# A change to a kernel

A Trainium2 kernel in Tile. Each change is traced through the code before it is run; then its result is given, and at the end why.

## The inputs

From the reference program:

~~~python
D_MODEL = 1024
BATCH = 1
SEQ = 2048
DEPTH = 1
D_INNER = D_MODEL
M_WIDTH = D_INNER // 2
M_HEADS = 4
M_HEAD_DIM = M_WIDTH // M_HEADS
H_WIDTH = D_INNER - M_WIDTH
H_GROUPS = 8
HYENA_ORDER = 2
N_DIR = 2
CHUNK = 128
FILTER_EMB = 33
FILTER_HIDDEN = 64
N_SIN = 3
DECAY_TARGET = 1e-2
FAST_DECAY_PCT = 0.3
SLOW_DECAY_PCT = 1.5
D_FF = 4 * D_MODEL
N_GATE = 2 * N_DIR * M_HEADS
EPS = 1e-6
OFF_MQ = 0
OFF_MK = OFF_MQ + M_WIDTH
OFF_HV = OFF_MK + M_WIDTH
OFF_HX1 = OFF_HV + H_WIDTH
OFF_HX2 = OFF_HX1 + H_WIDTH
N_CONV = OFF_HX2 + H_WIDTH
OFF_MV = N_CONV
OFF_MO = OFF_MV + M_WIDTH
OFF_GATE = OFF_MO + M_WIDTH
N_IN = OFF_GATE + N_GATE
kernel_name = "hybrid_mlstm_hyena_sandwich_block"
_drawn_inputs = setup_inputs
def setup_inputs(seed: int = 0) -> dict:
    key = jax.random.key(seed)
    ks = jax.random.split(key, 32)
    f32 = jnp.float32
    nrm = lambda k, shape, scale: jax.random.normal(k, shape, f32) * scale
    gain = lambda k, n: 1.0 + 0.05 * jax.random.normal(k, (n,), f32)
    i_bias = nrm(ks[6], (M_HEADS,), 0.1)
    f_bias = jnp.linspace(3.0, 6.0, M_HEADS, dtype=f32) + nrm(ks[7], (M_HEADS,), 0.1)
    i_bias_b = nrm(ks[8], (M_HEADS,), 0.1)
    f_bias_b = jnp.linspace(3.0, 6.0, M_HEADS, dtype=f32) + nrm(ks[9], (M_HEADS,), 0.1)
    return {
        "x": jax.random.normal(ks[0], (BATCH, SEQ, D_MODEL), f32),
        "norm_mix_pre": gain(ks[1], D_MODEL),
        "norm_mix_post": gain(ks[2], D_MODEL),
        "norm_mlp_pre": gain(ks[3], D_MODEL),
        "norm_mlp_post": gain(ks[4], D_MODEL),
        "w_in": nrm(ks[5], (D_MODEL, N_IN), D_MODEL ** -0.5),
        "b_gates": jnp.concatenate([i_bias, f_bias, i_bias_b, f_bias_b]),
        "conv_w": nrm(ks[10], (3, N_CONV), 3 ** -0.5),
        "conv_b": nrm(ks[11], (N_CONV,), 0.02),
        "mlstm_norm_w": gain(ks[12], M_WIDTH),
        "hyena_norm_w": gain(ks[13], H_WIDTH),
        "filt_w1": nrm(ks[14], (FILTER_EMB, FILTER_HIDDEN), FILTER_EMB ** -0.5),
        "filt_b1": nrm(ks[15], (FILTER_HIDDEN,), 0.02),
        "filt_w2": nrm(ks[16], (FILTER_HIDDEN, FILTER_HIDDEN), FILTER_HIDDEN ** -0.5),
        "filt_b2": nrm(ks[17], (FILTER_HIDDEN,), 0.02),
        "filt_w3": nrm(ks[18], (FILTER_HIDDEN, FILTER_HIDDEN), FILTER_HIDDEN ** -0.5),
        "filt_b3": nrm(ks[19], (FILTER_HIDDEN,), 0.02),
        "filt_w4": nrm(ks[20], (FILTER_HIDDEN, N_DIR * HYENA_ORDER * H_WIDTH), FILTER_HIDDEN ** -0.5),
        "filt_freq": 1.0 + 0.05 * jax.random.normal(ks[21], (N_SIN, FILTER_HIDDEN), f32),
        "filt_bias": nrm(ks[22], (HYENA_ORDER, H_WIDTH), 0.1),
        "w_out": nrm(ks[23], (D_INNER, D_MODEL), D_INNER ** -0.5),
        "w_mlp_in": nrm(ks[24], (D_MODEL, D_FF), D_MODEL ** -0.5),
        "w_mlp_out": nrm(ks[25], (D_FF, D_MODEL), D_FF ** -0.5),
    }
def setup_inputs(seed=0):
    import zlib
    import numpy as np
    out = dict(_drawn_inputs(seed))
    spreads = {}
    factors = {'filt_bias': 3.608}
    for name, (base, spread) in spreads.items():
        noise = np.random.default_rng([zlib.crc32(name.encode()), seed]).standard_normal(out[name].shape)
        drawn = base * np.exp(spread * noise) if base else spread * noise
        out[name] = __import__('jax').numpy.asarray(drawn.astype(out[name].dtype))
    for name, factor in factors.items():
        out[name] = (out[name] * factor).astype(out[name].dtype)
    return out
~~~

## The kernel

This version passes the check below. Parts that the changes do not touch are left out, as marked.

~~~python
import math
from contextlib import ExitStack
import numpy as np
import concourse.bass as bass
from concourse import mybir
F32 = mybir.dt.float32
F32R = mybir.dt.float32r
AF = mybir.ActivationFunctionType
ALU = mybir.AluOpType
AX = mybir.AxisListType
PSUM = bass.MemoryType.PSUM
DRAM = bass.MemoryType.DRAM
S = 2048
D = 1024
# ... lines 15 to 33 left out
    tp = 2.0 * np.pi
# ... lines 35 to 44 left out
    s1i = np.zeros((128, 2, 128))
# ... lines 46 to 53 left out
        s1i[q, 0, q] = wre.T / 4096
        s1i[q, 1, q] = wim.T / 4096
# ... lines 56 to 105 left out
    pos = np.arange(S, dtype=f32)[:, None]
# ... lines 107 to 117 left out
    pa, pb = p % 64, p // 64
    out["c_t"] = np.ascontiguousarray(-np.stack([tn[64 * pa + 2 * g + pb] for g in range(32)], axis=1))
    return out
class Builder:
    def __init__(self, nc, tc, io, out):
        self.nc, self.tc, self.io, self.out = nc, tc, io, out
        self.pe, self.dve, self.act, self.pool = nc.tensor, nc.vector, nc.scalar, nc.gpsimd
    def mm3(self, ps, w, x, first, last):
        pe = self.pe
        if not isinstance(x, tuple):
            pe.matmul(ps, w, x, start=first, stop=last)
            return
        pe.matmul(ps, w[1], x[0], start=first, stop=False)
        pe.matmul(ps, w[0], x[1], start=False, stop=False)
        pe.matmul(ps, w[0], x[0], start=False, stop=last)
    def split(self, hi, lo, src, eng_lo=None, eng_hi=None):
        eng_hi = eng_hi or self.act
        if eng_hi is self.act:
            self.act.copy(hi, src)
        else:
            eng_hi.tensor_copy(hi, src)
        (eng_lo or self.dve).tensor_tensor(lo, src, hi.bitcast(F32), ALU.subtract)
    def operand(self, wk, src, name, bufs, eng_lo=None, eng_hi=None, tags=None):
        if name not in SPLIT:
            return src
        tags = tags or ("hi" + name, "lo" + name)
        hi, lo = (wk.tile(list(src.shape), F32R, tag=t, name=t, bufs=n) for t, n in zip(tags, bufs))
        self.split(hi, lo, src, eng_lo, eng_hi)
        return hi, lo
    def stage_const(self, wk, name, src, shape, bufs):
        parts = name in SPLIT
        t = wk.tile(shape + [256 if parts else 128], F32R if parts else F32, tag="c" + name, name="c" + name, bufs=bufs)
        if parts:
            self.pool.dma_start(t, src)
        else:
            self.load(t, src)
        return t
    @staticmethod
    def pick(name, c):
        return (c[:, 0:128], c[:, 128:256]) if name in SPLIT else c
    @staticmethod
    def skew(n, lag, early, late, cost=1.0):
# ... lines 160 to 167 left out
    def weave(*parts):
        live = [[g, n, 0.0] for g, n in parts]
        while live:
            p = min(live, key=lambda q: q[2] / q[1])
            try:
                p[2] += next(p[0])
            except StopIteration:
                live.remove(p)
    def load(self, out, in_):
        self.nc.sync.dma_start(out, in_)
    def store(self, out, in_):
        self.nc.scalar.dma_start(out, in_)
    def rstd(self, pool, ss, n, w, tag):
        sd = pool.tile([128, w], F32, tag=tag + "_sd", name=tag + "_sd")
        self.act.activation(sd, ss, AF.Sqrt, scale=1.0 / n, bias=self.eps)
        r = pool.tile([128, w], F32, tag=tag + "_r", name=tag + "_r")
        self.dve.reciprocal(r, sd)
        return r
    def build(self):
        tc, nc = self.tc, self.nc
        with ExitStack() as c:
            cp = c.enter_context(tc.tile_pool(name="cp", bufs=1))
            dr = c.enter_context(tc.tile_pool(name="dr", bufs=1, space=DRAM))
            self.cp = cp
            self.eps = cp.tile([128, 1], F32, name="eps")
            nc.vector.memset(self.eps, EPS)
            self.eye = cp.tile([128, 128], F32, name="eye")
# ... lines 195 to 212 left out
            hp = hs.enter_context(tc.tile_pool(name="hp", bufs=1))
            self.hn = [[hp.tile([128, 8, 512], F32R, name=f"hn{b}{e}") for e in range(2)] for b in range(4)]
            with ExitStack() as c2:
                self.pw = pj.enter_context(tc.tile_pool(name="pwk", bufs=2))
                self.pp = pj.enter_context(tc.tile_pool(name="pps", bufs=4, space=PSUM))
                fk, fw, fp = (c2.enter_context(tc.tile_pool(name="kp", bufs=1, side="right")),
                              c2.enter_context(tc.tile_pool(name="kwk", bufs=2, side="right")),
                              c2.enter_context(tc.tile_pool(name="kps", bufs=2, space=PSUM, side="right")))
                conv = self.convolved(range(8, 20))
                with ExitStack() as c3:
                    self.weave((self.normalise(c3, conv), 45), (self.filter_net(fk, fw, fp), 35))
                fm = (c2.enter_context(tc.tile_pool(name="kmp", bufs=1, side="right")),
# ... lines 225 to 244 stand in the diff
            yield cost
            if i == 29:
                next(values)
        gen = self.gates()
        for i, cost in enumerate(values):
            yield cost
            if i >= 16 and i % 2 == 0:
# ... lines 252 to 260 stand in the diff
        w1 = kp.tile([66, 128], F32, name="w1")
        w23 = kp.tile([128, 2, 128], F32, name="w23")
        pool.memset(w1, 0.0)
        pool.memset(w23, 0.0)
        bf = kp.tile([128, 6], F32, name="bf")
        for i in range(2):
            o = 64 * i
            self.load(w1[33 * i:33 * i + 33, o:o + 64], io["filt_w1"])
# ... lines 269 to 275 left out
        for n in range(3):
            w = w1 if n == 0 else w23[:, n - 1, :]
            for q in range(4):
                cs = slice(q * 512, q * 512 + 512)
                rows = 66 if n == 0 else 128
# ... lines 281 to 284 left out
                yv = wk.tile([128, 512], F32, tag="kt", name="yv", bufs=3)
# ... lines 286 to 293 left out
        io, hid = self.io, self.hid
# ... lines 295 to 334 left out
                kt = wk.tile([128, 512], F32, tag="kt", name="kt", bufs=3)
# ... lines 336 to 355 left out
        io = self.io
        dve, act, pool = self.dve, self.act, self.pool
        wk, ps = pools
# ... lines 359 to 362 left out
            rd = wk.tile([128, 2, 512], F32, tag="rd", name="krd")
# ... lines 364 to 382 left out
    def norm_tile(self, wk, xt, wb, tag, bufs=2):
        ss = wk.tile([128, 1], F32, tag=tag + "ss", name="ss")
        xn = wk.tile([128, D], F32, tag=tag + "xn", name="xn", bufs=bufs)
        self.act.activation(xn, xt, AF.Square, accum_out=ss)
# ... lines 387 to 389 left out
    def transpose_split(self, ps, xn, hi, lo, c0, tag="tp", bufs=2):
        for half in range(2):
            pt = ps.tile([128, 512], F32, tag=tag, name="ptp", bufs=bufs).rearrange("p (q c) -> p q c", q=4)
            for q in range(4):
                k = 4 * half + q
                self.pe.transpose(pt[:, q, :], xn[:, 128 * k:128 * k + 128], self.eye)
            ho = hi[:, 4 * half:4 * half + 4, c0:c0 + 128]
            self.act.copy(ho, pt)
            self.dve.tensor_tensor(lo[:, 4 * half:4 * half + 4, c0:c0 + 128], pt, ho.bitcast(F32), ALU.subtract)
    def normalise(self, c, conv):
        tc, io = self.tc, self.io
        act, dve = self.act, self.dve
        wk = c.enter_context(tc.tile_pool(name="nwk", bufs=2))
        wb = wk.tile([128, D], F32, tag="wb", name="wb", bufs=1)
        xs = {}
        def fetch(t):
            xs[t] = wk.tile([128, D], F32, tag="xt", name="xt", bufs=4)
            self.load(xs[t], io["x"][0, 128 * t:128 * t + 128, :])
# ... lines 408 to 419 left out
                ss = wk.tile([128, 2], F32, tag="ss", name="ss")
                for i in range(2):
                    junk = wk.tile([128, D], F32, tag="junk", name="junk", bufs=1)
# ... lines 423 to 437 left out
        def fetch(q):
            raw = self.pw.tile([128, 520], F32, tag="wf", name="wf")[:, 0:nk * n].rearrange("p (k c) -> p k c", k=nk)
            self.load(raw, wv[:, nk * q:nk * q + nk, c0:c0 + n])
            return raw
        def chunk(raw):
            w = [self.pw.tile([128, 520], F32R, tag=f"w{e}", name=f"w{e}", bufs=4)[:, 0:nk * n]
                 .rearrange("p (k c) -> p k c", k=nk) for e in range(2)]
            self.split(w[0], w[1], raw)
            return w
# ... lines 447 to 454 left out
        io, wk, hn, cw = self.io, self.pw, self.hn, self.cw
# ... lines 456 to 510 left out
    def values_project(self):
        wk, act, dve, N = self.pw, self.act, self.dve, 260
        raws, chunks = {}, {}
        def fetch(g, q):
            raws[g, q] = self.in_weights(2560 + N * g, N)[0](q)
        def chunk(g, q):
            chunks[g, q] = self.in_weights(2560 + N * g, N)[1](raws.pop((g, q)))
        bg = self.cp_bg
        self.load(bg, self.io["b_gates"].partition_broadcast(128))
        fetch(3, 0)
        fetch(3, 1)
        yield 0.0
        self.gtile = wk.tile([128, 512], F32, tag="yc", name="gtile")
        self.gin = self.gtile[:, 0:256].rearrange("p (k c) -> p k c", k=2)
        chunk(3, 0)
        fetch(3, 2)
        chunk(3, 1)
# ... lines 528 to 534 stand in the diff
                for k in range(8):
                    self.mm3(pt, self.hn_tile(t, k), self.row_block(w, k), k == 0, k == 7)
# ... lines 537 to 543 left out
                self.store(self.vo[128 * t:128 * t + 128, N * g:N * g + n], st[:, 0:n])
                if g == 3:
                    for d in range(2):
                        c0 = 8 * d
# ... lines 548 to 563 stand in the diff
        pe, dve, act = self.pe, self.dve, self.act
        st_d = dt([128, 2], "st_d")
# ... lines 566 to 571 left out
        st, ms, sr, mr, gm, dc = self.small
# ... lines 573 to 584 left out
        act.activation(e, e, AF.Exp, scale=-1.0)
# ... lines 586 to 612 left out
        tmp, quant = rc, (r, e, u, l1)
        dve.tensor_scalar(mt, cm, ms[:, 0:1], None, ALU.max)
        act.activation(e, mt, AF.Exp, scale=-1.0, bias=ms[:, 0:1])
        dve.tensor_tensor(tmp, bc, mt, ALU.add)
        act.activation(u, tmp, AF.Exp, scale=-1.0)
        dve.tensor_tensor(gm, bc[:, 127:128], ms[:, 1:2], ALU.subtract)
        act.activation(l1, r, AF.Exp, bias=gm)
        dve.tensor_scalar(l1, l1, KSCALE, None, ALU.mult)
        act.activation(dc, gm, AF.Exp, bias=ms[:, 0:1])
# ... lines 622 to 631 left out
        pt = bank()
# ... lines 633 to 636 left out
        yield
        pt = bank()[:, 0, :]
        pe.matmul(pt[:, 0:64], rev, cm[:, 64:128], start=True, stop=True)
        dve.tensor_copy(cm[:, 64:128], pt[:, 0:64])
        yield
        pt = bank()[:, 0, :]
        pe.transpose(pt, cm, self.eye)
# ... lines 644 to 664 stand in the diff
                self.weights(*divmod(ready, 4))
                ready += 1
            steps = [s for s in (2 * ch - 12, 2 * ch - 11) if h < 3 and 0 <= s < 15]
            if n < 64:
                if steps:
                    self.state_step(h + 1, steps[0])
# ... lines 671 to 691 stand in the diff
        if "v" in which:
            v = m["v"] = wk.tile([128, 16, 129], F32, tag="v", name="v")
            self.load(v[:, :, 0:128], self.vo[:, 128 * h:128 * h + 128].rearrange("(c p) d -> p c d", p=128))
            self.pool.memset(v[:, :, 128:129], 1.0)
        if "q" in which:
# ... lines 697 to 704 stand in the diff
        m["kt", g] = wk.tile([128, 4, 128], F32, tag="ktr", name="ktr", bufs=4)
        self.act.copy(m["kt", g], pt)
    def state_step(self, h, step):
        m, wk, pool = self.mh[h], self.mwk, self.pool
        if step == 0:
            m["st"] = [wk.tile([128, 16, 129], F32, tag=f"st{d}", name=f"st{d}") for d in range(2)]
            pool.memset(m["st"][0][:, 0, :], 0.0)
# ... lines 712 to 718 stand in the diff
        if step == 0:
            weighted(0, 0)
            weighted(1, 3)
# ... lines 722 to 728 stand in the diff
                           start=True, stop=True)
        for d in range(2):
            ch = step if d == 0 else 15 - step
            col = 64 * d + 16 * h + step
            nxt = ch + 1 if d == 0 else ch - 1
            self.dve.scalar_tensor_tensor(sts[d][:, nxt, :], sts[d][:, ch, :], self.decay[:, col:col + 1], pv[:, d, :],
                                          ALU.mult, ALU.add)
    def weights(self, h, g):
        m, wk, pool = self.mh[h], self.mwk, self.pool
        mv = self.mrow.rearrange("(d r) t -> d r t", d=2)
        mb = m["mb", g] = wk.tile([128, 2, 4, 128], F32, tag="mb", name="mb", bufs=3)
# ... lines 740 to 746 stand in the diff
    def scores(self, h, ch):
        m, wk, ps, pe, act = self.mh[h], self.mwk, self.mps, self.pe, self.act
# ... lines 749 to 759 stand in the diff
        for d in range(2):
            col = 64 * d + 16 * h + ch
            act.activation(bs[:, d, :], pb[:, d, :], AF.Copy, scale=self.qt[:, 1, col:col + 1])
        for d in range(2):
            col = 64 * d + 16 * h + ch
            act.activation(mb[:, d, i, :], mb[:, d, i, :], AF.Exp, scale=-1.0, bias=self.qt[:, 0, col:col + 1])
        if i == 3:
            pm = m["pm", g] = wk.tile([128, 2, 4, 128], F32, tag="pm", name="pm")
            self.dve.scalar_tensor_tensor(pm, pS.unsqueeze(1).to_broadcast([128, 2, 4, 128]), KSCALE, mb,
                                          ALU.mult, ALU.mult)
    def values(self, h, ch):
# ... lines 771 to 788 stand in the diff
        ss = m["ss"]
        def denominators():
            ex = self.qt[:, 2, :].rearrange("p (d r) -> p r d", d=2)[:, 16 * h + 4 * g:16 * h + 4 * g + 4, :]
            nd = num[:, :, :, 128]
            dve.scalar_tensor_tensor(den, nd, -1.0, nd, ALU.mult, ALU.max)
            dve.tensor_tensor(den, den, ex, ALU.max)
            dve.reciprocal(den, den)
        def quotients():
            dve.tensor_tensor(nv, nv, den.unsqueeze(3).to_broadcast([128, 4, 2, 128]), ALU.mult)
        def gated():
            pool.tensor_tensor(hs, num[:, :, 0, 0:128], num[:, :, 1, 0:128], ALU.add)
            pool.tensor_tensor(hs, hs, m["o", g], ALU.mult)
        def squares():
            act.activation(sq, hs, AF.Square)
# ... lines 803 to 809 stand in the diff
                                   m["r"][:, c:c + 4].unsqueeze(2).to_broadcast([128, 4, 128]), ALU.mult)
        def stored():
            self.store(self.ym[:, 128 * h:128 * h + 128].rearrange("(c p) d -> p c d", p=128), ht)
# ... lines 813 to 815 left out
        self.later += [(self.now + t, f) for t, f in enumerate(work) if f]
    def hyena(self, pools):
        nc, io, tc, dt = self.nc, self.io, self.tc, self.dt
        pe, dve, act, pool = self.pe, self.dve, self.act, self.pool
        wk, ps = pools
        d1 = [dt([32, 128, 512], f"d1{o}") for o in range(2)]
        d2 = [dt([32, 128, 512], f"d2{o}") for o in range(2)]
        s1 = self.stage_const(wk, "s1", io["c_s1"], [128, 2], 1)
        s1i = self.stage_const(wk, "s1i", io["c_s1i"], [128, 2], 1)
        def bank(name):
            return ps.tile([128, 512], F32, tag="h", name=name)
        def pair(tag, bufs=2):
# ... lines 828 to 837 left out
        def fetch(h):
            ut = wk.tile([128, 512], F32, tag="us", name="ut")
            self.load(ut, self.vp[0][h])
            return self.operand(wk, ut, "s1", (2, 2), eng_lo=pool)
        yield from self.skew(16, 1, fetch, lambda h, u: first(0, h, u), 1.7)
        yield 6.0
        for o in range(2):
# ... lines 845 to 883 left out
            def gate(h):
                rd = pair("rd")
                self.load(rd, d2[o][2 * h:2 * h + 2].rearrange("r p c -> p r c"))
                xg = wk.tile([128, 512], F32, tag="us", name="xg")
                self.load(xg, self.vp[1][h])
                py = bank("py")
                for r in range(2):
                    x = self.operand(wk, rd[:, r, :], "s1i", (2, 2))
                    self.mm3(py, self.pick("s1i", s1i[:, r]), x, r == 0, r == 1)
                zt = wk.tile([128, 512], F32, tag="zz", name="zt", bufs=4)
                dve.tensor_tensor(zt, py, xg, ALU.mult)
                return self.operand(wk, zt, "s1", (2, 2), eng_lo=pool)
            yield from self.skew(16, 2, gate, lambda h, u: first(1, h, u), 3.4)
            yield 6.0
# ... lines 898 to 904 stand in the diff
        r = self.rstd(wk, s1, D, 1, tag)
        for e in range(2):
            cs = slice(512 * e, 512 * e + 512)
            self.dve.scalar_tensor_tensor(tmp[e], src[e], r, wb[:, cs], ALU.mult, ALU.mult)
            self.pool.tensor_tensor(res[:, cs], tmp[e], res[:, cs], ALU.add)
# ... lines 910 to 1003 stand in the diff
            def up(fc, hm, between):
# ... lines 1005 to 1014 stand in the diff
                               for e in range(2)])
                    self.split(w2[f][0], w2[f][1], wf, eng_lo=pool)
                    gh.append(wk.tile([128, 1024], F32R, tag=f"gh{f}", name="gh", bufs=1 + (f == 0)))
# ... lines 1018 to 1024 stand in the diff
                        rl = wk.tile([128, 512], F32, tag="rl", name="rl")
                        act.activation(rl, pt, AF.Relu)
                        dve.tensor_tensor(rl, rl, rl, ALU.mult)
                        self.split(gh[f][:, cs], gl[f][:, cs], rl)
                        between(2 * f + b)
                return gh, gl, w2
            def down(fc, t, g, acc):
                gh, gl, w2 = g
                ts = slice(128 * t, 128 * t + 128)
                for e in range(2):
                    cs = slice(512 * e, 512 * e + 512)
                    po = ps.tile([128, 512], F32, tag="mo", name="mo", bufs=3)
# ... lines 1037 to 1043 left out
            def finish(h, acc):
                xt = wk.tile([128, D], F32, tag="xt", name="xr", bufs=3)
                self.load(xt, self.x1[h])
                parts = (acc[:, 0, :], acc[:, 1, :])
                self.post(wk, parts, wb2, parts, xt, "fo")
                for b, dst in enumerate(self.rows(self.out[0], h)):
                    self.store(dst, xt[32 * b:32 * b + 32, :])
            def rescale(h):
                xt = wk.tile([128, D], F32, tag="xt", name="xt", bufs=3)
# ... lines 1053 to 1057 left out
            for half in range(2):
                acc = None
                for fc in range(n):
                    g = up(fc, hm, lambda i: [finish(t, old[t]) for t in (2 * i, 2 * i + 1)] if fc == 0 and half else None)
                    if fc == 0:
                        acc = [wp.tile([128, 2, 512], F32, tag=f"acc{t}", name=f"acc{t}") for t in range(8)]
                    if fc == n - 1 and half == 0:
                        hm = self.hm_tiles(hp)
                        xn = rescale(8)
# ... lines 1067 to 1073 stand in the diff
                    for t in range(8):
                        down(fc, t, g, acc)
                        if fc == n - 1:
                            finish(8 + t, acc[t])
    def hm_tiles(self, hp):
        return [[hp.tile([128, 8, 512], F32R, tag=f"hm{b}{e}", name=f"hm{b}{e}") for e in range(2)] for b in range(2)]
_INS = ["x", "norm_mix_pre", "norm_mix_post", "norm_mlp_pre", "norm_mlp_post", "w_in", "b_gates", "conv_w", "conv_b",
        "mlstm_norm_w", "hyena_norm_w", "filt_w1", "filt_b1", "filt_w2", "filt_b2", "filt_w3", "filt_b3", "filt_w4",
        "filt_freq", "filt_bias", "w_out", "w_mlp_in", "w_mlp_out"]
def kernel(**inputs):
# ... lines 1084 to 1087 left out
    arrays, io = {}, {}
    host = {n: np.ascontiguousarray(inputs[n]) for n in _INS}
    host.update(host_constants())
    for name, a in host.items():
        full = f"in_{name}_dram"
        arrays[full] = a
        io[name] = nc.dram_tensor(full, a.shape, mybir.dt.from_np(a.dtype), kind="ExternalInput").ap()
# ... lines 1095 to 1099 left out
~~~

## The check

Each version is built for the chip and then run in the instruction-level simulator with its race detector on. The run must end, and the outputs must be finite and agree with the reference within bounds. A version can fail by a data race, a semaphore race, a deadlock, NaN or inf, wrong values, a read of memory that it has not written, or a refusal by the build. The simulator fills memory that was never written with NaN and refuses most reads of bytes that still belong to an earlier tile. Tile gives a tile its slot at its first write; tiles of one tag take their slots in the order in which the code first writes them, while other ready work may be reordered; a deadlock over slots is found when the kernel is built.

## Change 1, to the kernel above

~~~diff
--- before.py
+++ after.py
@@ -225,20 +225,36 @@
                       c2.enter_context(tc.tile_pool(name="kmw", bufs=2, side="right")),
                       c2.enter_context(tc.tile_pool(name="kmps", bufs=1, space=PSUM, side="right")))
                 self.weave((conv, 250), (self.filters(fw, fm, fp), 125))
-            with ExitStack() as c2:
-                hyp = (c2.enter_context(tc.tile_pool(name="hwk", bufs=2, side="right")),
-                       c2.enter_context(tc.tile_pool(name="hps", bufs=3, space=PSUM, side="right")))
-                self.weave((self.project_rest(), 357), (self.long_conv(hyp), 310))
+            hy, early, late, ms = (c.enter_context(ExitStack()) for _ in range(4))
+            hyp = (hy.enter_context(tc.tile_pool(name="hwk", bufs=2, side="right")),
+                   hy.enter_context(tc.tile_pool(name="hps", bufs=3, space=PSUM, side="right")))
+            self.weave((self.project_rest(), 357), (self.long_conv(hyp, hy, early), 330))
             pj.close()
             hs.close()
-            with ExitStack() as c2:
-                for _ in self.mlstm(c2):
-                    pass
-            hp = c.enter_context(tc.tile_pool(name="hmp", bufs=1))
+            self.mtail = late.enter_context(tc.tile_pool(name="mtail", bufs=2, side="right"))
+            self.mwk = ms.enter_context(tc.tile_pool(name="mwk", bufs=2))
+            self.mps = ms.enter_context(tc.tile_pool(name="mps", bufs=5, space=PSUM))
+            rest = self.mlstm()
+            ms.close()
+            self.mpk.close()
+            oc = ExitStack()
+            out = self.out_proj(oc)
+            next(out)
+            rest()
+            late.close()
+            early.close()
+            hp = c.enter_context(tc.tile_pool(name="hmp", bufs=1, side="right"))
+            self.hmp = hp
             self.r1 = hp.tile([128, 16], F32, name="r1")
-            hm = self.hm_tiles(hp)
-            self.out_proj(hm)
-            self.mlp(hp, hm)
+            self.wb1 = hp.tile([128, D], F32, name="wb1")
+            self.load(self.wb1, self.io["norm_mlp_pre"].partition_broadcast(128))
+            self.hm = self.hm_tiles(hp)
+            self.w1p = c.enter_context(tc.tile_pool(name="w1p", bufs=2, side="right"))
+            self.h1p = c.enter_context(tc.tile_pool(name="h1p", bufs=2, space=PSUM, side="right"))
+            for _ in out:
+                pass
+            oc.close()
+            self.mlp()
     def project_rest(self):
         values = self.values_project()
         for i, cost in enumerate(self.convolved(range(8))):
@@ -252,9 +268,19 @@
                 next(gen, None)
         for _ in gen:
             pass
-    def long_conv(self, pools):
+    def long_conv(self, pools, hy, early):
         yield from self.spectra(pools)
         yield from self.hyena(pools)
+        hy.close()
+        self.mearly = early.enter_context(self.tc.tile_pool(name="mearly", bufs=1, side="right"))
+        self.mpk = early.enter_context(ExitStack())
+        self.mps0 = self.mpk.enter_context(self.tc.tile_pool(name="mps0", bufs=1, space=PSUM, side="right"))
+        self.mh = [{} for _ in range(4)]
+        self.head_loads(0, "kvq")
+        yield 4.0
+        for g in (0, 3, 1, 2):
+            self.turned(0, g)
+            yield 1.0
     def filter_net(self, kp, wk, ps):
         io = self.io
         pe, dve, act, pool = self.pe, self.dve, self.act, self.pool
@@ -528,7 +554,8 @@
         fetch(3, 3)
         chunk(3, 2)
         chunk(3, 3)
-        for g in (3, 2, 1, 0):
+        nxt = {3: 0, 0: 1, 1: 2}
+        for g in (3, 0, 1, 2):
             w = [chunks.pop((g, q)) for q in range(4)]
             for t in range(16):
                 pt = self.pp.tile([128, 512], F32, tag="pp", name="pt")[:, 0:N]
@@ -548,16 +575,16 @@
                         dve.tensor_tensor(self.gin[:, :, 64 * d + (15 - t if d else t):64 * d + 64:16],
                                           pt[:, n + c0:n + c0 + 8].rearrange("p (k h) -> p k h", k=2),
                                           bg[:, c0:c0 + 8].rearrange("p (k h) -> p k h", k=2), ALU.add)
-                if g > 0:
+                if g in nxt:
                     if t in (4, 10):
-                        fetch(g - 1, t // 10)
+                        fetch(nxt[g], t // 10)
                     if t == 15:
-                        chunk(g - 1, 0)
-                        fetch(g - 1, 2)
-                        chunk(g - 1, 1)
-                        fetch(g - 1, 3)
-                        chunk(g - 1, 2)
-                        chunk(g - 1, 3)
+                        chunk(nxt[g], 0)
+                        fetch(nxt[g], 2)
+                        chunk(nxt[g], 1)
+                        fetch(nxt[g], 3)
+                        chunk(nxt[g], 2)
+                        chunk(nxt[g], 3)
                 yield 2.7
     def gates(self):
         io, dt = self.io, self.dt
@@ -644,21 +671,14 @@
         dve.tensor_copy(mt, pt)
         self.store(self.mrow, mt)
         yield
-    def mlstm(self, c):
-        wk = self.mwk = c.enter_context(self.tc.tile_pool(name="mwk", bufs=2))
-        self.mps = c.enter_context(self.tc.tile_pool(name="mps", bufs=1, space=PSUM))
-        self.mh = [{} for _ in range(4)]
+    def mlstm(self):
         LAG = 5
-        self.head_loads(0, "kvq")
-        self.head_loads(1, "kq")
-        for g in (0, 1, 2, 3):
-            self.turned(0, g)
+        self.head_loads(1, "kvq")
         for step in range(15):
             self.state_step(0, step)
-            yield 0.6
         ready = 0
         self.later = []
-        for n in range(64 + LAG + 10):
+        for n in range(64 + LAG):
             self.now = n
             h, ch = divmod(n, 16)
             while ready < 16 and ready <= (n + 6) // 4:
@@ -671,21 +691,28 @@
                 self.scores(h, ch)
                 if h < 3 and 2 <= ch < 6:
                     self.turned(h + 1, (0, 3, 1, 2)[ch - 2])
-                if ch == 15 and h < 2:
-                    self.head_loads(h + 2, "kq")
-            if LAG <= n < 64 + LAG:
+            if LAG <= n:
                 self.values(*divmod(n - LAG, 16))
             if len(steps) > 1:
                 self.state_step(h + 1, steps[1])
-            if n % 16 == LAG and h < 3:
-                self.head_loads(h + 1, "v")
-            for t, f in self.later:
-                if t <= n:
-                    f()
-            self.later = [w for w in self.later if w[0] > n]
-            yield 1.6 if n < 64 + LAG else 0.5
+            if n == 8:
+                self.head_loads(2, "kvq")
+            if n == 32:
+                self.head_loads(3, "kq")
+            if n == 32 + LAG:
+                self.head_loads(3, "v")
+            self.issue(n)
+        def rest():
+            for n in range(64 + LAG, 64 + LAG + 10):
+                self.issue(n)
+        return rest
+    def issue(self, n):
+        for t, f in self.later:
+            if t <= n:
+                f()
+        self.later = [w for w in self.later if w[0] > n]
     def head_loads(self, h, which):
-        wk, m = self.mwk, self.mh[h]
+        wk, m = self.mwk if h else self.mearly, self.mh[h]
         if "k" in which:
             m["k"] = wk.tile([128, S], F32, tag="k", name="k")
             self.load(m["k"], self.qk[1][h])
@@ -697,8 +724,8 @@
             m["q"] = wk.tile([128, S], F32, tag="q", name="q")
             self.load(m["q"], self.qk[0][h])
     def turned(self, h, g):
-        m, wk = self.mh[h], self.mwk
-        pt = self.mps.tile([128, 512], F32, tag="m", name="ptk", bufs=6).rearrange("p (c e) -> p c e", c=4)
+        m, wk = self.mh[h], self.mearly
+        pt = self.mps0.tile([128, 512], F32, tag="kt", name="ptk").rearrange("p (c e) -> p c e", c=4)
         for i in range(4):
             cc = (4 * g + i) * 128
             self.pe.transpose(pt[:, i, :], m["k"][:, cc:cc + 128], self.eye)
@@ -712,7 +739,7 @@
             pool.memset(m["st"][1][:, 15, :], 0.0)
         v, sts = m["v"], m["st"]
         def weighted(d, g):
-            m["vw", d, g] = wk.tile([128, 4, 129], F32, tag=f"vw{d}", name=f"vw{d}", bufs=2)
+            m["vw", d, g] = self.mearly.tile([128, 4, 129], F32, tag=f"vw{d}", name=f"vw{d}", bufs=2)
             c0 = 64 * d + 16 * h + 4 * g
             pool.tensor_tensor(m["vw", d, g], v[:, 4 * g:4 * g + 4, :],
                                self.qt[:, 3, c0:c0 + 4].unsqueeze(2).to_broadcast([128, 4, 129]), ALU.mult)
@@ -722,7 +749,7 @@
         if step % 4 == 0 and step < 12:
             weighted(0, step // 4 + 1)
             weighted(1, 2 - step // 4)
-        pv = self.mps.tile([128, 512], F32, tag="m", name="pv", bufs=6)[:, 0:258].rearrange("p (d e) -> p d e", d=2)
+        pv = self.mps.tile([128, 512], F32, tag="m", name="pv")[:, 0:258].rearrange("p (d e) -> p d e", d=2)
         for d in range(2):
             ch = step if d == 0 else 15 - step
             self.pe.matmul(pv[:, d, :], m["kt", ch // 4][:, ch % 4, :], m["vw", d, ch // 4][:, ch % 4, :],
@@ -740,7 +767,7 @@
         for d in range(2):
             r0 = 16 * h + 4 * g
             self.load(mb[:, d], mv[d, r0:r0 + 4, :].partition_broadcast(128))
-        o = m["o", g] = wk.tile([128, 4, 128], F32, tag="o", name="o", bufs=3)
+        o = m["o", g] = self.mtail.tile([128, 4, 128], F32, tag="o", name="o", bufs=3)
         self.load(o, self.vo[512 * g:512 * g + 512, 512 + 128 * h:640 + 128 * h].rearrange("(c p) d -> p c d", p=128))
         pool.affine_select(mb[:, 0], mb[:, 0], [[0, 4], [1, 128]], ALU.is_ge, BIG, base=0, channel_multiplier=-1)
         pool.affine_select(mb[:, 1], mb[:, 1], [[0, 4], [-1, 128]], ALU.is_ge, BIG, base=0, channel_multiplier=1)
@@ -749,11 +776,11 @@
         g, i = divmod(ch, 4)
         q, k, sts = m["q"], m["k"], m["st"]
         if i == 0:
-            m["S"] = ps.tile([128, 4, 128], F32, tag="s", name="pS", bufs=2)
+            m["S"] = self.mps0.tile([128, 4, 128], F32, tag="s", name="pS", bufs=2)
         mb, pS = m["mb", g], m["S"]
         cs = slice(128 * ch, 128 * ch + 128)
         pe.matmul(pS[:, i, :], k[:, cs], q[:, cs], start=True, stop=True)
-        pb = ps.tile([128, 512], F32, tag="m", name="pb", bufs=6)[:, 0:258].rearrange("p (d e) -> p d e", d=2)
+        pb = ps.tile([128, 512], F32, tag="m", name="pb")[:, 0:258].rearrange("p (d e) -> p d e", d=2)
         bs = m["bs", ch] = wk.tile([128, 2, 129], F32, tag="bs", name="bs", bufs=7)
         for d in range(2):
             pe.matmul(pb[:, d, :], q[:, cs], sts[d][:, ch, :], start=True, stop=True)
@@ -771,18 +798,18 @@
         m, wk, ps, pe, act, dve, pool = self.mh[h], self.mwk, self.mps, self.pe, self.act, self.dve, self.pool
         g, i = divmod(ch, 4)
         if ch == 0:
-            m["ht"] = wk.tile([128, 16, 128], F32, tag="ht", name="ht")
-            m["ss"] = wk.tile([128, 16], F32, tag="ss", name="ss")
+            m["ht"] = self.mtail.tile([128, 16, 128], F32, tag="ht", name="ht")
+            m["ss"] = self.mtail.tile([128, 16], F32, tag="ss", name="ss")
         if i == 0:
-            m["num"] = wk.tile([128, 4, 2, 129], F32, tag="num", name="num")
+            m["num"] = self.mtail.tile([128, 4, 2, 129], F32, tag="num", name="num")
         num, pm, ht = m["num"], m["pm", g], m["ht"]
-        pa = ps.tile([128, 512], F32, tag="m", name="pa", bufs=6)[:, 0:258].rearrange("p (d e) -> p d e", d=2)
+        pa = ps.tile([128, 512], F32, tag="m", name="pa")[:, 0:258].rearrange("p (d e) -> p d e", d=2)
         for d in range(2):
             pe.matmul(pa[:, d, :], pm[:, d, i, :], m["v"][:, ch, :], start=True, stop=True)
         dve.tensor_tensor(num[:, i], pa, m["bs", ch], ALU.add)
         if i < 3:
             return
-        den = wk.tile([128, 4, 2], F32, tag="den", name="den")
+        den = self.mtail.tile([128, 4, 2], F32, tag="den", name="den")
         hs = ht[:, 4 * g:4 * g + 4, :]
         nv = num[:, :, :, 0:128]
         sq = num[:, 0:2].rearrange("p c d e -> p (c d e)")[:, 0:512]
@@ -803,7 +830,7 @@
         def sums():
             dve.tensor_reduce(ss[:, 4 * g:4 * g + 4], sq.rearrange("p (c e) -> p c e", c=4), AX.X, ALU.add)
         def roots():
-            m["r"] = self.rstd(wk, ss, 128, 16, "mr")
+            m["r"] = self.rstd(self.mtail, ss, 128, 16, "mr")
         def scaled():
             for c in range(0, 16, 4):
                 pool.tensor_tensor(ht[:, c:c + 4, :], ht[:, c:c + 4, :],
@@ -898,7 +925,7 @@
     def post(self, wk, src, wb, tmp, res, tag):
         ss = wk.tile([128, 2], F32, tag=tag + "ss", name="pss")
         for e in range(2):
-            junk = wk.tile([128, 512], F32, tag="junk2", name="junk2", bufs=1)
+            junk = wk.tile([128, 512], F32, tag="junk", name="junk", bufs=1) if tmp[e] is src[e] else tmp[e]
             self.act.activation(junk, src[e], AF.Square, accum_out=ss[:, e:e + 1])
         s1 = wk.tile([128, 1], F32, tag=tag + "s1", name="ps1")
         self.dve.tensor_tensor(s1, ss[:, 0:1], ss[:, 1:2], ALU.add)
@@ -910,94 +937,123 @@
     def rows(self, ap, h):
         v = ap.rearrange("(a h b) c -> h b a c", a=32, h=16)
         return [v[h, b] for b in range(4)]
-    def out_proj(self, hm):
+    def out_proj(self, c):
+        tc, io = self.tc, self.io
+        pe, dve, act, pool = self.pe, self.dve, self.act, self.pool
+        wp = c.enter_context(tc.tile_pool(name="owp", bufs=1))
+        wk = c.enter_context(tc.tile_pool(name="owk", bufs=2))
+        ps = c.enter_context(tc.tile_pool(name="ops", bufs=2, space=PSUM))
+        s1i = self.stage_const(wp, "s1i", io["c_s1i"], [128, 2], 1)
+        wo = [wp.tile([128, 8, D], F32R, name=f"wo{e}") for e in range(2)]
+        wb = wp.tile([128, D], F32, name="wbo")
+        ss1 = wp.tile([128, 16], F32, name="ss1")
+        yw = wp.tile([128, 8], F32, name="yw")
+        for i, n in enumerate(("mlstm_norm_w", "hyena_norm_w")):
+            self.load(yw[:, 4 * i:4 * i + 4], io[n].rearrange("(k p) -> p k", p=128))
+        def scratch(name):
+            return wk.tile([128, D], F32, tag="x1", name=name, bufs=3)
+        def weight(k):
+            wf = scratch("wf")
+            self.load(wf, io["w_out"][128 * k:128 * k + 128, :])
+            act.activation(wo[0][:, k, :], wf, AF.Copy, scale=yw[:, k:k + 1])
+            dve.scalar_tensor_tensor(wo[1][:, k, :], wf, yw[:, k:k + 1], wo[0][:, k, :].bitcast(F32),
+                                     ALU.mult, ALU.subtract)
+        def gate(h):
+            rd = scratch("rd").rearrange("p (r c) -> p r c", r=2)
+            self.load(rd, self.d2[2 * h:2 * h + 2].rearrange("r p c -> p r c"))
+            xg = wk.tile([128, 512], F32, tag="xg", name="xg", bufs=1)
+            self.load(xg, self.vp[2][h])
+            zt = wk.tile([128, 512], F32, tag="yz", name="yz")
+            py = ps.tile([128, 512], F32, tag="tp", name="py")
+            for r in range(2):
+                x = self.operand(wk, rd[:, r, :], "s1i", (2, 2))
+                self.mm3(py, self.pick("s1i", s1i[:, r]), x, r == 0, r == 1)
+            dve.tensor_tensor(zt, py, xg, ALU.mult)
+            act.activation(xg, zt, AF.Square)
+            ss = wk.tile([128, 8], F32, tag="hss", name="hss")
+            dve.tensor_reduce(ss, xg.rearrange("p (g c) -> p g c", c=64), AX.X, ALU.add)
+            rr = self.rstd(wk, ss, 64, 8, "hr")
+            zg = zt.rearrange("p (g c) -> p g c", c=64)
+            pool.tensor_tensor(zg, zg, rr.unsqueeze(2).to_broadcast([128, 8, 64]), ALU.mult)
+            return zt
+        def turned(src, tag):
+            y = [wk.tile([128, 4, 128], F32R, tag=f"{tag}{e}", name=f"{tag}{e}") for e in range(2)]
+            pt = ps.tile([128, 512], F32, tag="tp", name="ptp").rearrange("p (q c) -> p q c", q=4)
+            for q in range(4):
+                pe.transpose(pt[:, q, :], src[:, 128 * q:128 * q + 128], self.eye)
+            self.split(y[0], y[1], pt)
+            return y
+        def mixed(h):
+            yt = wk.tile([128, 512], F32, tag="ym", name="ymt")
+            for b, src in enumerate(self.rows(self.ym, h)):
+                self.load(yt[32 * b:32 * b + 32, :], src)
+            return turned(yt, "yhm")
+        def part(po, y, k0):
+            for e in range(2):
+                cs = slice(512 * e, 512 * e + 512)
+                for k in range(4):
+                    self.mm3(po[e], (y[0][:, k, :], y[1][:, k, :]), (wo[0][:, k0 + k, cs], wo[1][:, k0 + k, cs]),
+                             k0 == 4 and k == 0, k0 == 0 and k == 3)
+        def banks():
+            return [ps.tile([128, 512], F32, tag=f"po{e}", name=f"po{e}") for e in range(2)]
+        def finish(h, po):
+            xt = wk.tile([128, D], F32, tag="xt", name="xt")
+            for b, src in enumerate(self.rows(io["x"][0], h)):
+                self.load(xt[32 * b:32 * b + 32, :], src)
+            x1 = scratch("x1")
+            self.post(wk, po, wb, (x1[:, 0:512], x1[:, 512:1024]), xt, "po")
+            self.store(self.x1[h], xt)
+            act.activation(x1, xt, AF.Square, accum_out=ss1[:, h:h + 1])
+            act.activation(ss1[:, h:h + 1], ss1[:, h:h + 1], AF.Sqrt, scale=1.0 / D, bias=self.eps)
+            dve.reciprocal(self.r1[:, h:h + 1], ss1[:, h:h + 1])
+            if h < 8:
+                dve.scalar_tensor_tensor(x1, xt, self.r1[:, h:h + 1], self.wb1, ALU.mult, ALU.mult)
+                return x1
+        zs, pos = {}, {}
+        zs[0] = gate(0)
+        for k in (4, 5, 6, 7):
+            weight(k)
+        zs[1] = gate(1)
+        self.load(wb, io["norm_mix_post"].partition_broadcast(128))
+        pos[0] = banks()
+        part(pos[0], turned(zs.pop(0), "yhz"), 4)
+        for k in range(4):
+            weight(k)
+        yield
+        ym = {0: mixed(0)}
+        yz, xns = {}, {}
+        for i in range(18):
+            if i + 2 < 16:
+                zs[i + 2] = gate(i + 2)
+            if i + 1 < 16:
+                yz[i + 1] = turned(zs.pop(i + 1), "yhz")
+                ym[i + 1] = mixed(i + 1)
+            if i < 16:
+                if i > 0:
+                    pos[i] = banks()
+                    part(pos[i], yz.pop(i), 4)
+                part(pos[i], ym.pop(i), 0)
+                xns[i] = finish(i, pos.pop(i))
+            if 2 <= i and i - 2 < 8:
+                self.transpose_split(ps, xns.pop(i - 2), *self.hm[(i - 2) // 4], 128 * ((i - 2) % 4))
+            if i == 13:
+                wf = scratch("wf1").rearrange("p (k f) -> p k f", k=8)
+                self.load(wf, self.io["w_mlp_in"].rearrange("(k p) f -> p k f", p=128)[:, :, 0:128])
+                self.w1_first = self.mlp_weights(wf)
+            yield
+    def mlp_weights(self, wf):
+        w1 = [self.w1p.tile([128, 8, 128], F32R, tag=f"w1{e}", name=f"w1{e}") for e in range(2)]
+        self.split(w1[0], w1[1], wf, eng_lo=self.pool)
+        return w1
+    def mlp(self):
         tc, nc, io = self.tc, self.nc, self.io
-        pe, dve, act, pool = self.pe, self.dve, self.act, self.pool
-        with ExitStack() as c:
-            wp = c.enter_context(tc.tile_pool(name="owp", bufs=1))
-            wk = c.enter_context(tc.tile_pool(name="owk", bufs=2))
-            ps = c.enter_context(tc.tile_pool(name="ops", bufs=2, space=PSUM))
-            s1i = self.stage_const(wp, "s1i", io["c_s1i"], [128, 2], 1)
-            wo = [wp.tile([128, 8, D], F32R, name=f"wo{e}") for e in range(2)]
-            wb = wp.tile([128, D], F32, name="wbo")
-            self.load(wb, io["norm_mix_post"].partition_broadcast(128))
-            wb1 = wp.tile([128, D], F32, name="wbm")
-            self.load(wb1, io["norm_mlp_pre"].partition_broadcast(128))
-            ss1 = wp.tile([128, 16], F32, name="ss1")
-            yw = wp.tile([128, 8], F32, name="yw")
-            for i, n in enumerate(("mlstm_norm_w", "hyena_norm_w")):
-                self.load(yw[:, 4 * i:4 * i + 4], io[n].rearrange("(k p) -> p k", p=128))
-            def weight(k):
-                wf = wk.tile([128, D], F32, tag="x1", name="wf")
-                self.load(wf, io["w_out"][128 * k:128 * k + 128, :])
-                act.activation(wo[0][:, k, :], wf, AF.Copy, scale=yw[:, k:k + 1])
-                dve.scalar_tensor_tensor(wo[1][:, k, :], wf, yw[:, k:k + 1], wo[0][:, k, :].bitcast(F32),
-                                         ALU.mult, ALU.subtract)
-            def gate(h):
-                rd = wk.tile([128, 2, 512], F32, tag="rd", name="rd")
-                self.load(rd, self.d2[2 * h:2 * h + 2].rearrange("r p c -> p r c"))
-                xg = wk.tile([128, 512], F32, tag="xg", name="xg")
-                self.load(xg, self.vp[2][h])
-                yt = wk.tile([128, D], F32, tag="yt", name="yt", bufs=3)
-                for b, src in enumerate(self.rows(self.ym, h)):
-                    self.load(yt[32 * b:32 * b + 32, 0:512], src)
-                py = ps.tile([128, 512], F32, tag="py", name="py", bufs=1)
-                for r in range(2):
-                    x = self.operand(wk, rd[:, r, :], "s1i", (2, 2))
-                    self.mm3(py, self.pick("s1i", s1i[:, r]), x, r == 0, r == 1)
-                zt = yt[:, 512:1024]
-                dve.tensor_tensor(zt, py, xg, ALU.mult)
-                act.activation(xg, zt, AF.Square)
-                ss = wk.tile([128, 8], F32, tag="hss", name="hss")
-                dve.tensor_reduce(ss, xg.rearrange("p (g c) -> p g c", c=64), AX.X, ALU.add)
-                rr = self.rstd(wk, ss, 64, 8, "hr")
-                zg = zt.rearrange("p (g c) -> p g c", c=64)
-                pool.tensor_tensor(zg, zg, rr.unsqueeze(2).to_broadcast([128, 8, 64]), ALU.mult)
-                return yt
-            def project(h, yt):
-                xt = wk.tile([128, D], F32, tag="xt", name="xt")
-                for b, src in enumerate(self.rows(io["x"][0], h)):
-                    self.load(xt[32 * b:32 * b + 32, :], src)
-                yh = [wk.tile([128, 8, 128], F32R, tag=f"yh{e}", name=f"yh{e}") for e in range(2)]
-                self.transpose_split(ps, yt, yh[0], yh[1], 0)
-                po = [ps.tile([128, 512], F32, tag=f"po{e}", name=f"po{e}") for e in range(2)]
-                for e in range(2):
-                    cs = slice(512 * e, 512 * e + 512)
-                    for k in range(8):
-                        self.mm3(po[e], (yh[0][:, k, :], yh[1][:, k, :]), (wo[0][:, k, cs], wo[1][:, k, cs]),
-                                 k == 0, k == 7)
-                x1 = wk.tile([128, D], F32, tag="x1", name="x1")
-                self.post(wk, po, wb, (x1[:, 0:512], x1[:, 512:1024]), xt, "po")
-                self.store(self.x1[h], xt)
-                act.activation(x1, xt, AF.Square, accum_out=ss1[:, h:h + 1])
-                self.act.activation(ss1[:, h:h + 1], ss1[:, h:h + 1], AF.Sqrt, scale=1.0 / D, bias=self.eps)
-                dve.reciprocal(self.r1[:, h:h + 1], ss1[:, h:h + 1])
-                if h < 8:
-                    dve.scalar_tensor_tensor(x1, xt, self.r1[:, h:h + 1], wb1, ALU.mult, ALU.mult)
-                return x1
-            def prepare(h, xn):
-                if h < 8:
-                    self.transpose_split(ps, xn, *hm[h // 4], 128 * (h % 4))
-            for k in range(8):
-                weight(k)
-            yts, xns = {}, {}
-            for i in range(18):
-                if i < 16:
-                    yts[i] = gate(i)
-                if 1 <= i < 17:
-                    xns[i - 1] = project(i - 1, yts.pop(i - 1))
-                if i >= 2:
-                    prepare(i - 2, xns.pop(i - 2))
-    def mlp(self, hp, hm):
-        tc, nc, io = self.tc, self.nc, self.io
+        hp, hm, wb = self.hmp, self.hm, self.wb1
         pe, dve, act, pool = self.pe, self.dve, self.act, self.pool
         FC = 2
         with ExitStack() as c:
             wp = c.enter_context(tc.tile_pool(name="mwp", bufs=1))
             wk = c.enter_context(tc.tile_pool(name="mlwk", bufs=2))
             ps = c.enter_context(tc.tile_pool(name="mlps", bufs=2, space=PSUM))
-            wb = wp.tile([128, D], F32, name="wb1")
-            self.load(wb, io["norm_mlp_pre"].partition_broadcast(128))
             wb2 = wp.tile([128, D], F32, name="wb2")
             self.load(wb2, io["norm_mlp_post"].partition_broadcast(128))
             w1v = io["w_mlp_in"].rearrange("(k p) f -> p k f", p=128)
@@ -1005,10 +1061,12 @@
                 gh, gl, w2 = [], [], []
                 for f in range(FC):
                     ff = fc * FC + f
-                    wf = wk.tile([128, 8, 128], F32, tag="wf", name="wf")
-                    self.load(wf, w1v[:, :, 128 * ff:128 * ff + 128])
-                    w1 = [wk.tile([128, 8, 128], F32R, tag=f"w1{e}", name=f"w1{e}") for e in range(2)]
-                    self.split(w1[0], w1[1], wf, eng_lo=pool)
+                    if self.w1_first:
+                        w1, self.w1_first = self.w1_first, None
+                    else:
+                        wf = wk.tile([128, 8, 128], F32, tag="wf", name="wf")
+                        self.load(wf, w1v[:, :, 128 * ff:128 * ff + 128])
+                        w1 = self.mlp_weights(wf)
                     wf = wk.tile([128, D], F32, tag="wf", name="wf2")
                     self.load(wf, io["w_mlp_out"][128 * ff:128 * ff + 128, :])
                     w2.append([wk.tile([128, D], F32R, tag=f"w2{f}{e}", name=f"w2{e}", bufs=1 + (f == 0))
@@ -1018,7 +1076,7 @@
                     gl.append(wk.tile([128, 1024], F32R, tag=f"gl{f}", name="gl", bufs=1 + (f == 0)))
                     for b in range(2):
                         cs = slice(512 * b, 512 * b + 512)
-                        pt = ps.tile([128, 512], F32, tag="h1", name="h1")
+                        pt = self.h1p.tile([128, 512], F32, tag="h1", name="h1")
                         for k in range(8):
                             self.mm3(pt, (w1[0][:, k, :], w1[1][:, k, :]), (hm[b][0][:, k, :], hm[b][1][:, k, :]),
                                      k == 0, k == 7)
@@ -1067,7 +1125,7 @@
                         for t in range(8):
                             nxt = rescale(9 + t) if t < 7 else None
                             down(fc, t, g, acc)
-                            self.transpose_split(ps, xn, *hm[t // 4], 128 * (t % 4), bufs=1)
+                            self.transpose_split(ps, xn, *hm[t // 4], 128 * (t % 4))
                             xn = nxt
                         old = acc
                         continue
~~~

### Trace

1. Inventory, in diff order.
- `build`: stacks `hy`, `early`, `late`, `ms`. `mtail` is right SBUF; `mwk` and `mps` (5 banks) are left. `out_proj` becomes a generator, and `hmp`, `w1p`, `h1p` move right.
- `long_conv`: closes `hy`, opens `mearly` and `mps0`, loads head 0 and transposes its keys.
- `values_project`: group order 3, 0, 1, 2 through `nxt`.
- `mlstm`: new load points, `issue`, `rest`.
- `head_loads`, `turned`, `weighted`, `weights`, `scores`, `values`: tiles move to `mearly`, `mtail`, `mps0`.
- `post`: the square's junk output goes into `tmp[e]` unless it aliases `src[e]`.
- `out_proj`: split into halves with new tags `yz`, `yhz`, `ym`, `yhm`, tag `x1` now with three buffers, and an early `w1_first`.
- `mlp`: uses `w1_first`, `h1p`, and `tp` with two buffers.

2. PSUM banks. During the convolution `pps` has 5 and `hps` has 3. After `hy.close()`, `mps0` holds `kt` 1 plus `s` 2, so 5+3=8. In the head loop `mps` 5 plus `mps0` 3 is 8. In `out_proj`, `tp` 2, `po0` 2, `po1` 2 and `h1p` 2 make 8, with `mps` and `mps0` closed first. In the MLP, `mo` 3, `tp` 2 and `h1` 2 make 7. The Trainium skill's PSUM page gives 8 banks of 2 KiB, so all four totals fit.

3. Pool nesting. Right side: `hwk` closes, then `mearly`, then `mtail`. `late.close()` precedes `early.close()`, and `mpk.close()` pops only its PSUM pool, leaving nothing to pop twice. Left side: `mwk` closes before `owp` opens. `oc.close()` precedes the MLP pools. Last in, first out holds on each side.

4. Does `head_loads(0, "kvq")` read `vo` before it is stored? Head 0 needs columns 0:128, written by group 0 (0:260), now second in order. Values yield 64×2.7=172.8 of the 357 planned, so group 0 ends near 184+86=270, or 76 percent. The load comes after all of the convolution, whose tail costs 4+4 of 330, nominally near 97 percent. Keys and queries come from `convolved(range(8))`, earlier still. The spectra costs are left out, but the nominal margin is wide.

5. Head loop. Head 0 sits in `mearly`; heads 1, 2, 3 share two `mwk` slots per tag. Head 2 loads at n=8 into the second slot. Head 3 `k`,`q` load at n=32; head 1's last `scores(1,15)` is at n=31. Head 3 `v` loads at n=37; the last `values(1,15)` is at n=36. Its first reader `state_step(3,0)` is at ch=6, n=38, and `turned(3,·)` runs at n=34 to 37 on `k` only. Each of these `k`, `q` and `v` loads follows the last reader of its slot and precedes the first reader of its data.

6. Key transposes: `ktr` has four slots. Head 0's four are written in the convolution and read by 15 state steps before n=2, where `turned(1,0)` wants one. The later heads finish their state steps at ch=13 before the next head's ch=2. `vw0` and `vw1` keep two buffers each. `st` for head 2 at n=22 takes head 0's slot, last read at n=15. No slot cycle appears.

7. Does `rest()` touch closed pools? The printed deferred functions use `num`, `den`, `ht`, `ss`, `m["o", g]` and the `rstd` tiles, all now in `mtail`, which is open until `late.close()`. `pm` and `bs` are read only in the immediate part of `values`, which ends at n=68; `v` is read there and, earlier, in `state_step`. `mixed(0)`, the first read of `ym`, follows the generator's `yield`, after `rest()` has issued the stores.

8. `out_proj` slots. `yz` holds two: `gate(2)` reuses `zs[0]`, which was transposed before the yield; `gate(3)` reuses `zs[1]`, transposed in trip 0. `x1` has three: at trip 2 live are X0, X1 and the gate's `rd`, and X2 takes `rd`'s slot once its operands are read. X0 is then transposed and trip 3's `rd` takes its slot. Each first write here comes in the code after the last reader of the slot it needs, so no wait points forward. Trip 13's `wf1` comes when no `x1` is held, since `finish` returns nothing from h=8 on. Trips 16 and 17 touch neither `pos` nor `zs`.

9. Accumulation. `part(..., 4)` sets start at k=0 and `part(..., 0)` sets stop at k=3. Each `po` bank holds one group, so a `tp` matmul in between clears bits in another bank only. Rows 4 to 7 of `wo` carry the hyena weights and `yw` columns 4:8 its gains. `weight(4..7)` precede the first part and 0..3 the second.

10. `post` in `out_proj`: `tmp[e]` is a slice of `x1`, `src[e]` is PSUM, so the square lands in `x1` and is then overwritten by the scaled product. In the MLP `parts` is the same tuple twice, so the junk tile is used and `acc` survives.

11. `w1_first` takes columns 0:128 and is consumed at fc=0, f=0, then set to None. `r1`, `wb1` and `hm` are assigned before the generator resumes; `finish` and `transpose_split` first use them after that. The second `hm_tiles(hp)` reuses the same tags.

12. Space in `out_proj`. Right: 65536 (`hm`) + 4096 + 64 + 16384 (`w1p`) = 86080. Left `owp`: 65536 + 4096 + about 96, plus `s1i` at 2048 if split and 1024 if not. Left `owk`: 12288 + 2048 + 4096 + 8192 + 4096 + 8192 + 8192 = 47104, small tiles about 448, plus 8192 if `s1i` is split. Sum: about 213600 split, 204384 unsplit, plus `cp`. The Trainium skill's SBUF page gives about 208 KiB (212992) usable. The members of `SPLIT` and most of `cp` are left out, so this stays open: unsplit fits with about 8 KB for `cp`, split would not.

13. The older `out_proj` adds to about 209504 if split, leaving only about 3,300 bytes for `cp`, which holds `eye` and other constants. That is possible but narrow, so the split case is not excluded. Elsewhere: the head loop's pools are near 182 KB and the MLP near 199 KB. At the overlap of `oc` with `mearly` (41152) and `mtail` (about 31 KB) the sum is at most about 200 KB.

14. Weighing. No ordering, slot, bank or value fault follows from the printed lines. The main hazard is the build refusing the `out_proj` space. The riskiest new access is the early read of `vo` for head 0, closed by `for g in (3, 0, 1, 2)` together with the weave weights. The forecast is a pass, with a space refusal as the chief alternative.

Verdict before the run: it passes the check (chance of passing: 66 in 100).

### Result

The version passed the check.

## Why change 1 passed

A near version produced NaN or inf:

~~~text
NonfiniteError: vo_83 has 163840 nan elements, 62.5%
~~~

From that version to this one:

~~~diff
--- before.py
+++ after.py
@@ -555,5 +555,6 @@
         chunk(3, 2)
         chunk(3, 3)
-        for g in (3, 2, 1, 0):
+        nxt = {3: 0, 0: 1, 1: 2}
+        for g in (3, 0, 1, 2):
             w = [chunks.pop((g, q)) for q in range(4)]
             for t in range(16):
@@ -575,14 +576,14 @@
                                           pt[:, n + c0:n + c0 + 8].rearrange("p (k h) -> p k h", k=2),
                                           bg[:, c0:c0 + 8].rearrange("p (k h) -> p k h", k=2), ALU.add)
-                if g > 0:
+                if g in nxt:
                     if t in (4, 10):
-                        fetch(g - 1, t // 10)
+                        fetch(nxt[g], t // 10)
                     if t == 15:
-                        chunk(g - 1, 0)
-                        fetch(g - 1, 2)
-                        chunk(g - 1, 1)
-                        fetch(g - 1, 3)
-                        chunk(g - 1, 2)
-                        chunk(g - 1, 3)
+                        chunk(nxt[g], 0)
+                        fetch(nxt[g], 2)
+                        chunk(nxt[g], 1)
+                        fetch(nxt[g], 3)
+                        chunk(nxt[g], 2)
+                        chunk(nxt[g], 3)
                 yield 2.7
     def gates(self):
~~~

`head_loads(0, "kvq")` now sits inside `long_conv`, woven with `project_rest`. Its load of `self.vo[:, 128 * h:128 * h + 128]` needs columns 0:128 of all 16 row tiles. Group 0 alone writes them, with `N * g` equal to 0. Tile orders a read behind writes the code has already traced; a store traced later cannot supply it.

The near version walks `for g in (3, 2, 1, 0)`, so group 0 comes last. Its message counts 163840 NaN, 62.5% of 262144, and 262144 is 2048 × 128, exactly the slice. 163840 / (128 × 128) is 10, so likely 6 of 16 row tiles were stored when the load was traced. The message names `vo_83` but not the reading instruction.

Here the order is `(3, 0, 1, 2)`. At the same point of the weave 54 of the 64 tile trips are done, and group 0 ends after trip 32, a margin of 22 trips. `nxt = {3: 0, 0: 1, 1: 2}` keeps fetches and chunks in step with that order. Heads 1 to 3 load `v` in `mlstm`, after the whole weave. The deciding rule, that memory never written holds NaN, comes from the check; the order comes from the code.

On a chip. No chip run of this version is shown, and a pass in the simulator leaves that open.

The trace in hindsight. The forecast was right. Step 4 decided it: group 0's columns serve head 0, and its end near 270 of 357 recounts as 183.6 + 86.4 = 270. Step 4 rested on left-out `spectra` costs for its nominal 97 percent; the near run supplies the real position, 10 tile trips before the end. Steps 12 and 13 left space open. The totals 213600, 204384 and 209504 recount, and the pass settles that the build finds room; with about 208 KiB usable, that points to `s1i` unsplit. Steps 5 to 8 also recount, and the pass agrees with their finding of no slot cycle.

To carry over. When a load moves into a generator woven with its producer, find which loop trips write the loaded columns and where the weave weights place the load; the producer's group order must finish those trips first in code order.
